# A change to a kernel

A Trainium2 kernel in raw Bass. Each change is traced through the code before it is run; then its result is given, and at the end why.

## The inputs

From the reference program:

~~~python
D_MODEL = 1024
BATCH = 1
SEQ = 1024
DEPTH = 2
DEC_BATCH = 1
DEC_SEQ = 32
PAST_LEN = 1024
CHUNK = 64
HEAD_DIM = 64
A_HEADS = 8
A_KV = 2
A_GROUP = A_HEADS // A_KV
IDX_HEADS = 4
IDX_DIM = 64
IDX_SCALE = (IDX_DIM ** -0.5) * (IDX_HEADS ** -0.5)
TOPK_MAX = 256
Q_BLOCK = 128
B_HEADS = 4
B_KV = 1
B_GROUP = B_HEADS // B_KV
WINDOW = 128
WIN_CHUNKS = WINDOW // CHUNK
M_HEADS = 4
N_MEM = 256
ROPE_THETA = 10000.0
EPS = 1e-6
A_W = A_HEADS * HEAD_DIM
B_W = B_HEADS * HEAD_DIM
M_W = M_HEADS * HEAD_DIM
MIX_W = A_W + B_W + M_W
IN_WIDTHS = (A_W, A_KV * HEAD_DIM, A_KV * HEAD_DIM, IDX_HEADS * IDX_DIM, IDX_DIM, IDX_HEADS,
             B_W, B_KV * HEAD_DIM, B_KV * HEAD_DIM, M_W, MIX_W)
IN_W = sum(IN_WIDTHS)
kernel_name = "hybrid_stream_dsa_swa_sink_mem_step"
_drawn_inputs = setup_inputs
def setup_inputs(seed: int = 0) -> dict:
    key = jax.random.key(seed)
    ks = jax.random.split(key, 18)
    f32 = jnp.float32
    nrm = lambda k, shape, scale: (jax.random.normal(k, shape, f32) * scale).astype(f32)
    return {
        "x_prompt": nrm(ks[0], (BATCH, SEQ, D_MODEL), 1.0),
        "x_sample": nrm(ks[1], (DEC_BATCH, DEC_SEQ, D_MODEL), 1.0),
        "mem_prompt": nrm(ks[2], (BATCH, N_MEM, D_MODEL), 1.0),
        "cache_a_k": nrm(ks[3], (DEPTH, DEC_BATCH, PAST_LEN, A_KV, HEAD_DIM), 1.0),
        "cache_a_v": nrm(ks[4], (DEPTH, DEC_BATCH, PAST_LEN, A_KV, HEAD_DIM), 1.0),
        "cache_idx_k": nrm(ks[5], (DEPTH, DEC_BATCH, PAST_LEN, IDX_DIM), 1.0),
        "cache_swa_k": nrm(ks[6], (DEPTH, DEC_BATCH, WINDOW, B_KV, HEAD_DIM), 1.0),
        "cache_swa_v": nrm(ks[7], (DEPTH, DEC_BATCH, WINDOW, B_KV, HEAD_DIM), 1.0),
        "cache_mem_k": nrm(ks[8], (DEPTH, DEC_BATCH, N_MEM, M_HEADS, HEAD_DIM), 1.0),
        "cache_mem_v": nrm(ks[9], (DEPTH, DEC_BATCH, N_MEM, M_HEADS, HEAD_DIM), 1.0),
        "g_norm": 1.0 + nrm(ks[10], (DEPTH, D_MODEL), 0.01),
        "w_in": nrm(ks[11], (DEPTH, D_MODEL, IN_W), D_MODEL ** -0.5),
        "sink": nrm(ks[12], (DEPTH, B_HEADS), 0.5),
        "g_mem": 1.0 + nrm(ks[13], (DEPTH, D_MODEL), 0.01),
        "w_mem_kv": nrm(ks[14], (DEPTH, D_MODEL, 2 * M_W), D_MODEL ** -0.5),
        "w_out": nrm(ks[15], (DEPTH, MIX_W, D_MODEL), MIX_W ** -0.5),
        "g_final": 1.0 + nrm(ks[16], (D_MODEL,), 0.01),
    }
def setup_inputs(seed=0):
    import zlib
    import numpy as np
    out = dict(_drawn_inputs(seed))
    spreads = {}
    factors = {'g_norm': 5.248, 'sink': 8.0, 'g_mem': 5.55, 'g_final': 5.716}
    for name, (base, spread) in spreads.items():
        noise = np.random.default_rng([zlib.crc32(name.encode()), seed]).standard_normal(out[name].shape)
        drawn = base * np.exp(spread * noise) if base else spread * noise
        out[name] = __import__('jax').numpy.asarray(drawn.astype(out[name].dtype))
    for name, factor in factors.items():
        out[name] = (out[name] * factor).astype(out[name].dtype)
    return out
~~~

## The kernel

This version passes the check below. Parts that the changes do not touch are left out, as marked.

~~~python
from contextlib import ExitStack
import concourse.bass as bass
from concourse import mybir
ALU = mybir.AluOpType
ACT = mybir.ActivationFunctionType
F32 = mybir.dt.float32
BF16 = mybir.dt.bfloat16
U32 = mybir.dt.uint32
I32 = mybir.dt.int32
AX_X = mybir.AxisListType.X
P = 128
D_MODEL = 1024
KD = D_MODEL // P
SEQ, DEC, PAST, N_MEM, DEPTH = 1024, 32, 1024, 256, 2
CHUNK, HD = 64, 64
NT = SEQ // P
SMP = NT
TILES = NT + 1
NTOK = SEQ + DEC
ROWS = [P] * NT + [DEC]
A_HEADS, A_KV, IDX_HEADS, B_HEADS, M_HEADS = 8, 2, 4, 4, 4
TOPK = min(256, SEQ // 4)
assert TOPK == min(256, (PAST + DEC) // 4)
SM_SCALE = HD ** -0.5
IDX_SCALE = HD ** -0.5 * IDX_HEADS ** -0.5
EPS = 1e-6
NEG = -3.0e38
C_AQ, C_AK, C_AV, C_IQ, C_IK, C_IW, C_BQ, C_BK, C_BV, C_MQ, C_GATE, C_END = (
    0, 512, 640, 768, 1024, 1088, 1092, 1348, 1412, 1476, 1732, 2756)
R_IQ, R_AK, R_IK, R_BQ, R_BK, R_END = 0, 256, 384, 512, 768, 896
NKEYS = [P * (t + 1) for t in range(NT)] + [PAST + DEC]
KEY_OFF = [sum(NKEYS[:t]) for t in range(TILES + 1)]
SEARCHED = [t for t in range(TILES) if NKEYS[t] > TOPK]
NS = len(SEARCHED)
SLOT = [0, 2, 1, 3]
SAMPLE_PARTS = {"KEYS": [(0, 0, 256), (0, 256, 512), (1, 0, 196), (1, 196, 452)],
                "QUERIES": [(0, 0, 256), (0, 256, 512), (1, 0, 256)]}
NORMS = TILES + N_MEM // P
# ... lines 39 to 45 left out
    t, kind, _ = item
# ... lines 47 to 70 left out
    at, early = [[] for _ in range(last[len(ITEMS) - 1] + 1)], []
    for i in range(1, len(ITEMS)):
        units, before = score_steps(i), buffer_of(i)[1]
# ... lines 74 to 80 left out
def attention_steps():
# ... lines 82 to 84 left out
        for i, _ in groups:
# ... lines 86 to 103 left out
        t, kind, kv = ITEMS[q[1]]
# ... lines 105 to 116 left out
    steps, waiting, mixes = [("EXTRA",)] + early, [], []
    for b, groups in enumerate(plan):
        steps += out[b] + masks[b] + [("ADD",) + s[1:] for s in out[b]]
        steps += scores[b]
        for i, g in groups:
            if ITEMS[i][0] == 0 and g == 0:
                steps.append(("DIVIDE", i))
            steps.append(("PT", i, g))
        steps += mixes
        mixes = []
        for s in products(plan[b - 1]) if b else []:
            (mixes if s[0] == "MIX" and s[2] else steps).append(s)
# ... lines 129 to 135 stand in the diff
        if last == "PT" != s[0]:
            order += scores
            scores = []
        if s[0] == "QK" and s[1]:
# ... lines 140 to 144 left out
def buffer_of(i):
    same = [n for n, it in enumerate(ITEMS) if (it[1] == "A") == (ITEMS[i][1] == "A")]
    at = same.index(i)
    return at % 2, same[at - 2] if at >= 2 else None
# ... lines 149 to 155 stand in the diff
        if t:
            steps.append(("KEYS_T", t - 1))
        steps += index[2:3]
        if t >= TILES - CACHE_GROUPS:
            steps.append(("CACHE", t - TILES + CACHE_GROUPS))
# ... lines 161 to 180 left out
def numbered(steps):
    score, turn, att = {}, {}, {}
# ... lines 183 to 195 left out
ITEMS = item_list()
# ... lines 197 to 208 left out
def turn_use(step, q=0):
    return TURN_USE[step + (("q", q),)]
def hybrid_stream_kernel(nc, x_prompt, x_sample, mem_prompt, cache_a_k, cache_a_v, cache_idx_k,
# ... lines 212 to 215 left out
    with ExitStack() as ctx:
        def sb(name, shape, dt=F32):
            return ctx.enter_context(nc.sbuf_tensor(name, shape, dt))
        first_sem = []
        def sem(name):
            s = ctx.enter_context(nc.semaphore(name))
            first_sem.append(s)
            return s
# ... lines 224 to 228 left out
        rope_sb = sb("rope_sb", [P, TILES, 128])
        window_mask = sb("window_mask", [P, 2 * P])
        no_mask = sb("no_mask", [P, 2 * P])
# ... lines 232 to 238 stand in the diff
        hT = sb("hT", [P, KD * NTOK])
        hT_v = hT[:, :].rearrange("p (k n) -> p k n", k=KD)
        prob_a = [hT[:, 4224 * b:4224 * (b + 1)] for b in range(2)]
        w_slot = [sb(f"w_slot{i}", [P, KD, 512]) for i in range(2)]
        query_mem = sb("query_mem", [P, 4 * NTOK])
# ... lines 244 to 257 left out
        bias = sb("bias", [P, KEY_OFF[TILES]])
# ... lines 259 to 263 left out
        x_sb = [g[:, 0:D_MODEL] for g in gate_raw]
        mem_wk = w_slot[1][:, :, 256:512]
        mem_wv = [x[:, :].rearrange("p (k n) -> p k n", k=4) for x in x_sb]
        prob_bm = [sb(f"prob_bm{b}", [P, 4 * 256]) for b in range(2)]
        work = sb("work", [P, 7744])
        relu_sb = [work[:, 1056 * b:1056 * (b + 1)] for b in range(2)]
        prob_t = [work[:, 2112 + 512 * b:2624 + 512 * b] for b in range(3)] + [sb("prob_t3", [P, 512])[:, :]]
# ... lines 271 to 276 stand in the diff
        index_relu = [prob_bm[b][:, :] for b in range(2)]
        signs = [work[:, 3648 + 528 * c:4176 + 528 * c].bitcast(BF16) for c in range(len(BY_ACT))]
        cache_k_sb = work[:, 3648:4672].rearrange("p (b n) -> p b n", b=NT)
        cache_i_sb = work[:, 4672:5696].rearrange("p (b n) -> p b n", b=NT)
        cache_w_sb = work[:, 5696:5824]
# ... lines 282 to 288 left out
        sink_arg = [sb(f"sink_arg{b}", [P, B_HEADS]) for b in range(2)]
        inv_sum = [sb(f"inv_sum{b}", [P, 32]) for b in range(2)]
        inv_turned = [[sb(f"inv_turned{b}_{bm}", [P, 32]) for bm in range(2)] for b in range(2)]
        norm_sb = sb("norm_sb", [P, KD, P])
        top = [sb(f"top{b}", [P, 8]) for b in range(4)]
        neg_top = [sb(f"neg_top{b}", [P, 4]) for b in range(4)]
        found, bit, trial, flips, kept = (sb(n, [P, NS], U32) for n in ("found", "bit", "trial", "flips", "kept"))
# ... lines 296 to 302 stand in the diff
        x_loaded = [sem(f"x_loaded{b}") for b in range(2)]
# ... lines 304 to 306 left out
        w_loaded = [sem(f"w_loaded{i}") for i in range(2)]
# ... lines 308 to 310 left out
        square_done = sem("square_done")
        mean_done = sem("mean_done")
        rstd_done = sem("rstd_done")
        x_normed = sem("x_normed")
# ... lines 315 to 351 left out
        def scores_taken(eng, step):
            u = SCORE_USE[step]
            eng.wait_ge(score_free[u % 2], u // 2 + 1)
        def turn_made(eng, step, q=0):
            eng.wait_ge(turn_full, turn_use(step, q) + 1)
        def turn_taken(eng, step, q=0):
            g = turn_use(step, q)
            eng.wait_ge(turn_free[g % 2], g // 2 + 1)
        def probs_written(eng, i, j):
            eng.wait_ge(prob_done, QK_DONE.index((i, j)) + 1)
# ... lines 362 to 375 left out
        def x_rows(t, layer=DEPTH):
            if layer == 0:
                return x_prompt[0, t * P:(t + 1) * P, :] if t < SMP else x_sample[0]
            return x_dram[t * P:t * P + ROWS[t], :]
        def x_parts(t, layer=DEPTH):
            if t < SMP:
                return [(x_sb[t % 2][:, :], x_rows(t, layer))]
            return [(x_sb[t % 2][DEC * j:DEC * (j + 1), 0:256], x_rows(t, layer)[:, 256 * j:256 * (j + 1)])
                    for j in range(4)]
        def rope_rows(ops, eng, x, w, heads, r, t, seq, before, done):
# ... lines 386 to 390 left out
            ops.tensor_tensor(w[:, :, 0:half], x[:, :, half:HD], table(HD, HD + half), ALU.mult).then_inc(seq, 1)
            ops.tensor_tensor(w[:, :, half:HD], x[:, :, 0:half], table(HD + half, 2 * HD), ALU.mult
                              ).then_inc(seq, 1)
            eng.wait_ge(seq, before + 2)
# ... lines 395 to 415 stand in the diff
                for i, t in enumerate(SEARCHED):
                    nc.gpsimd.memset(quota[:, i:i + 1], float(2 * TOPK - NKEYS[t]) if t in BY_ACT else float(TOPK))
                nc.gpsimd.memset(window_mask[:, :], 0.0).then_inc(start_made, 1)
                pool.wait_ge(start_made, 2)
                nc.gpsimd.affine_select(out=ident[:, :], in_=ident[:, :], compare_op=ALU.not_equal, fill=1.0,
                                        base=0, pattern=[[-1, P]], channel_multiplier=1).then_inc(start_made, 1)
                pool.wait_ge(start_made, 3)
                nc.gpsimd.memset(window_mask[0:CHUNK, 2 * P - CHUNK:], NEG).then_inc(start_made, 1)
# ... lines 424 to 429 stand in the diff
                def _(sp):
                    def w_cols(slot, c0, c1):
                        sp.dma_start(w_slot[slot][:, :, 0:c1 - c0],
# ... lines 433 to 457 stand in the diff
                        sp.dma_start(cache_i_sb[:, :, HD * c:HD * (c + 1)],
                                     cache_idx_k[layer, 0].rearrange("(b p) d -> p b d", p=P)
                                     ).then_inc(cache_loaded, 16)
                        sp.dma_start(cache_w_sb[:, HD * c:HD * (c + 1)],
                                     cache_swa_k[layer, 0].rearrange("p h d -> p (h d)")).then_inc(cache_loaded, 16)
                    sp.dma_start(cache_m_sb, cache_mem_k[layer, 0].rearrange(rows, p=P)).then_inc(cache_loaded, 16)
                    def kv_store(t):
# ... lines 465 to 469 left out
                        at = slice(t * P, (t + 1) * P) if t < SMP else slice(0, DEC)
                        sp.dma_start(a_k[layer, 0, at].rearrange(flat), k[0:r, R_AK:R_AK + P]).then_inc(done, 16)
                        sp.dma_start(a_v[layer, 0, at].rearrange(flat), a_v_sb[0:r, t if t < SMP else NT + 8, :]
                                     ).then_inc(done, 16)
                        sp.dma_start(i_k[layer, 0, at], k[0:r, R_IK:R_IK + HD]).then_inc(done, 16)
                        if t >= NT - 1:
                            b_k, b_v = (p_swa_k, p_swa_v) if t < SMP else (s_swa_k, s_swa_v)
                            at = slice(0, P) if t < SMP else slice(P - DEC, P)
                            sp.dma_start(b_k[layer, 0, at].rearrange(flat), k[0:r, R_BK:R_BK + HD]).then_inc(done, 16)
                            sp.dma_start(b_v[layer, 0, at].rearrange(flat),
                                         b_v_sb[0:r, t if t < SMP else NT + 1, :]).then_inc(done, 16)
# ... lines 481 to 499 left out
                    sp.dma_start(s_swa_k[layer, 0, 0:P - DEC], cache_swa_k[layer, 0, DEC:P]).then_inc(mem_stored, 16)
                    sp.dma_start(s_swa_v[layer, 0, 0:P - DEC], cache_swa_v[layer, 0, DEC:P]).then_inc(mem_stored, 16)
# ... lines 502 to 537 left out
                    def tile_load(t):
                        if t < 2:
                            for b in range(2):
                                sp.wait_ge(gate_stored[b], 16 * sum(gate_stores(f) for f in range(b, KD, 2)))
# ... lines 542 to 544 left out
                        for tile, rows in x_parts(t, layer):
                            sp.dma_start(tile, rows).then_inc(x_loaded[t % 2], 16)
# ... lines 547 to 549 left out
                    def norm_turn(t, bm):
# ... lines 551 to 558 left out
                        for u in range(2):
                            src = rows[4 * u:4 * u + 4, :].rearrange("(a k) q -> a k q", a=1)
                            sp.dma_start(norm_sb[HD * u:HD * (u + 1), 4 * bm:4 * bm + 4, 0:r],
                                         src.broadcast_to([HD, 4, r])).then_inc(norm_loaded[bm], 16)
# ... lines 563 to 570 left out
                    for t in range(1, TILES):
                        norm_turn(t, 1)
                        norm_turn(t, 0)
# ... lines 574 to 580 stand in the diff
                    sp.wait_ge(mem_stored, 16 * 6)
                @block.tensor
                def _(pe):
# ... lines 584 to 588 left out
                    def turn(step, q, blocks, pitch=P):
                        g = turn_use(step, q)
                        if g >= 2:
                            pe.wait_ge(turn_free[g % 2], g // 2)
                        flat = turn_ps[g % 2].rearrange("p k n -> p (k n)")
                        for i, src in enumerate(blocks):
                            r, c = src.shape[0], src.shape[1]
                            last = nc.tensor.transpose(flat[0:c, pitch * i:pitch * i + r], src, ident[0:r, 0:r])
                        last.then_inc(turn_full, 1)
# ... lines 598 to 604 left out
                    def project(out, cols, lhs, w, done=None):
                        for k in range(KD):
                            last = nc.tensor.matmul(out[:, 0:cols], lhs(k), w[:, k, 0:cols],
                                                    start=(k == 0), stop=(k == KD - 1))
                        return last
                    for step in STEPS:
                        kind = step[0]
# ... lines 612 to 620 stand in the diff
                                pe.wait_ge(cache_loaded, 16 * 6)
                            if c < 4:
# ... lines 623 to 629 left out
                        elif kind == "MEM":
# ... lines 631 to 634 left out
                            out, lhs = score_buffer(step), lambda k: memhT[:, k, m * P:(m + 1) * P]
# ... lines 636 to 640 left out
                        elif kind == "MEM_T":
                            m = step[1]
                            scores_taken(pe, ("MEM", m))
                            turn(step, 0, [mem_k_sb[m][:, P * j:P * (j + 1)] for j in range(2)])
                        elif kind in ("KEYS", "QUERIES"):
                            t = step[1]
# ... lines 647 to 663 stand in the diff
                            f = step[1]
                            if f == 0:
# ... lines 666 to 672 stand in the diff
                            for c, o in enumerate(gate_banks(f)):
                                for k in range(KD):
                                    last = nc.tensor.matmul(o, w[:, k, :], hT_v[:, k, THIRD * c:THIRD * (c + 1)],
                                                            start=(k == 0), stop=(k == KD - 1))
# ... lines 677 to 803 left out
                def _(act):
# ... lines 805 to 813 left out
                    for step in scalar_order(STEPS):
                        kind = step[0]
                        if kind == "COUNT":
                            counted += 1
                            act.wait_ge(trial_ready, counted)
                            for c, t in enumerate(BY_ACT):
                                r, i = ROWS[t], SEARCHED.index(t)
                                ins = nc.scalar.activation(signs[c][0:r, 0:NKEYS[t]], bias[0:r, KEY_OFF[t]:KEY_OFF[t + 1]],
                                                           ACT.Sign, bias=neg_trial[0:r, i:i + 1],
                                                           accum_out=count[0:r, i:i + 1])
                            ins.then_inc(act_counted, 1)
# ... lines 825 to 833 stand in the diff
                            c = step[1]
                            bank, free = turned(step)
                            if c < 4:
                                dst = akT if c < 2 else ikT
                                dst = dst[:, SEQ + 512 * (c % 2):SEQ + 512 * (c % 2 + 1)].rearrange("p (g n) -> p g n", g=4)
# ... lines 839 to 841 left out
                            else:
                                ins = nc.scalar.copy(bkT[:, SEQ:SEQ + P], bank[:, 0, :])
                            ins.then_inc(free, 1)
                        elif kind == "MEM":
# ... lines 846 to 852 stand in the diff
                        elif kind == "MEM_T":
# ... lines 854 to 859 stand in the diff
                            ps, free = scores(step)
# ... lines 861 to 863 left out
                            second = 512 - C_IK
                            def put(dst, c0, c1):
                                if t == SMP:
                                    slot, at = (0, c0 - C_AK) if c1 <= C_IK else (1, c0 - C_IK)
# ... lines 868 to 870 left out
                                c0, c1 = (c0 - C_AK, c1 - C_AK) if c1 <= C_IK else (c0 + second, c1 + second)
# ... lines 872 to 933 left out
                        elif kind == "QK":
# ... lines 935 to 940 left out
                            act.wait_ge(neg_top_done, QK_DONE.index((i, j)) + 1)
                            if what == "A":
                                pair = j // chunks_of(i)
                                for u in range(A_KV):
                                    head, neg = 2 * u + pair, neg_b[0:r, 2 * pair + u:2 * pair + u + 1]
                                    p, col = prob[0:r, 1056 * head:1056 * head + NKEYS[t]], sum_cols(i, head)
                                    ins = nc.scalar.activation(p, p, ACT.Exp, bias=neg, scale=SM_SCALE,
                                                               accum_out=sums[t % 2][0:r, col:col + 1])
# ... lines 949 to 953 left out
                            for slot in range(4):
                                at, col = slice(256 * slot, 256 * slot + w), sum_cols(i, slot)
                                ins = nc.scalar.activation(prob[0:r, at], prob[0:r, at],
                                                           ACT.Exp, bias=neg_b[0:r, slot:slot + 1], scale=SM_SCALE,
                                                           accum_out=sums[t % 2][0:r, col:col + 1])
# ... lines 959 to 967 left out
                @block.gpsimd
                def _(pool):
                    for step in STEPS:
                        kind = step[0]
# ... lines 972 to 990 stand in the diff
                            pool.wait_ge(gate_loaded[t % 2], 16 * (t // 2 + 1))
                            pool.wait_ge(norm_loaded[bm], 32 * t)
                            nc.gpsimd.tensor_tensor(gate_sb[t % 2][:, k, 0:r], gate_sb[t % 2][:, k, 0:r],
                                                    norm_sb[:, k, 0:r], ALU.mult).then_inc(gate_scaled[bm], 1)
                @block.vector
                def _(dve):
# ... lines 997 to 1062 left out
                    def search_step(i, before, base, per_step):
# ... lines 1064 to 1072 left out
                        for c, t in enumerate(SEARCHED):
                            if t not in BY_ACT:
                                linked(nc.vector.tensor_scalar(tie_a[0:ROWS[t], 0:NKEYS[t]], scored(c),
                                                               value[0:ROWS[t], c:c + 1], None, ALU.is_ge, ALU.add,
                                                               accum_out=count[0:ROWS[t], c:c + 1]))
# ... lines 1078 to 1085 left out
                    for step in STEPS:
                        kind = step[0]
# ... lines 1088 to 1101 stand in the diff
                                       memhT[:, 4 * q:4 * q + 4, (n - TILES) * P:(n - TILES + 1) * P])
                                g = gamma[:, int(n >= TILES), 4 * q:4 * q + 4].rearrange("p (k a) -> p k a", a=1)
                                nc.vector.tensor_tensor(dst, bank[:, :, 0:r], g.broadcast_to([P, 4, r]), ALU.mult
                                                        ).then_inc(free, 1)
# ... lines 1106 to 1111 stand in the diff
                            rope_rows(nc.vector, dve, x, w, R_END // HD, r, t, dve_seq, order.n, rope_done)
                            order.n += 3
                            w, w_abs, w_neg, w_sign = (a[0:r, t, :] for a in (iw, iw_abs, iw_neg, iw_sign))
                            link(nc.vector.tensor_scalar(w_neg, w, -IDX_SCALE, None, ALU.mult))
# ... lines 1116 to 1144 left out
                        elif kind == "TOPK":
                            for b in range(2):
                                dve.wait_ge(kv_stored[b], 16 * kv_dmas(b, TILES))
                            for t in range(TILES):
                                if t not in SEARCHED:
                                    s = bias[:, KEY_OFF[t]:KEY_OFF[t + 1]]
# ... lines 1151 to 1156 stand in the diff
                            i, j = step[1:]
# ... lines 1158 to 1163 stand in the diff
                            if what == "A":
                                pair, c = j // chunks_of(i), j % chunks_of(i)
                                n, k0, at, top_at = NKEYS[t], KEY_OFF[t], 512 * c, 2 * pair
                                w = min(512, n - at)
# ... lines 1168 to 1177 left out
                                if n > 1024:
                                    at, c = 1024, 0
# ... lines 1180 to 1187 left out
                                nc.vector.tensor_scalar(neg_b[0:r, top_at:top_at + 2],
                                                        top_b[0:r, 4 * c + top_at:4 * c + top_at + 2], -SM_SCALE, None,
                                                        ALU.mult).then_inc(neg_top_done, 1)
# ... lines 1191 to 1194 left out
                            for slot in range(4):
                                at = slice(256 * slot, 256 * slot + w)
                                ins = nc.vector.tensor_tensor_reduce(
                                    prob[0:r, at], ps[0:r, at], mask, 1.0, -3.4e38, ALU.add, ALU.max,
                                    top_b[0:r, slot:slot + 1])
# ... lines 1200 to 1209 stand in the diff
                                                        ).then_inc(neg_top_done, 1)
                        elif kind == "EXTRA":
                            ps, free = scores(step)
                            signal(nc.vector.tensor_copy(extra_sb[:, :, :], ps[0:DEC, :].rearrange(
                                "p (g n) -> p g n", g=2)[:, :, 0:4 * DEC]), free, SCORE_USE[step] // 2 + 1)
                        elif kind == "SCALE":
# ... lines 1216 to 1225 left out
                            at = slice(8 * bm, 8 * bm + 8)
                            link(nc.vector.reciprocal(inv_sum[b][0:r, at], sums[b][0:r, at]))
                            signal(nc.vector.transpose(inv_turned[b][bm][0:r, :], inv_sum[b][0:r, :]), inv_made[bm], t)
                        elif kind == "DIVIDE":
                            i = step[1]
                            t, what, _ = ITEMS[i]
# ... lines 1232 to 1234 left out
                            if what == "B":
                                for u in range(2):
                                    at = slice(cols[2 * u], cols[2 * u] + 2)
# ... lines 1238 to 1240 left out
                            for u in range(2):
                                at = slice(cols[2 * u], cols[2 * u] + 2)
                                ins = nc.vector.reciprocal(inv_sum[t][0:r, at], sums[t][0:r, at])
                            link(ins)
                            for slot in range(4):
                                at = (1056 if what == "A" else 256) * slot
# ... lines 1247 to 1258 left out
                        elif kind == "MIX":
# ... lines 1260 to 1262 left out
                            dve.wait_ge(pv_done, ATT_GROUP[(i, len(groups_of(ITEMS[i])) - 1)] + 1)
# ... lines 1264 to 1272 left out
                            nc.vector.tensor_tensor(mixed_t[b][:, k, 0:r], (out_bm_ps if bm else out_a_ps)[:, :, 0:r],
                                                    gate_sb[b][:, k, 0:r], ALU.mult
                                                    ).then_inc(mixed_bm if bm else mixed_a, 1)
                        elif kind == "ADD":
# ... lines 1277 to 1283 stand in the diff
                                                        ALU.add).then_inc(free, 1)
                                continue
                            nc.vector.tensor_tensor(x_sb[t % 2][0:r, cols], ps[0:r, 0:512], x_sb[t % 2][0:r, cols],
                                                    ALU.add).then_inc(free, 1)
# ... lines 1288 to 1294 left out
        with nc.Block() as block:
            @block.sync
            def _(sp):
                sp.dma_start(g_final_sb, g_final.rearrange("(a n) -> a n", a=1).broadcast_to([P, D_MODEL])
                             ).then_inc(params_loaded, 16)
                for t in range(TILES):
                    sp.dma_start(last_x[t][0:ROWS[t], :], x_rows(t)).then_inc(last_loaded[t], 16)
                for t in range(TILES):
                    sp.wait_ge(x_added, t + 1)
                    dst = y_prompt[0, t * P:(t + 1) * P, :] if t < SMP else y_sample[0]
                    sp.dma_start(dst, last_x[t][0:ROWS[t], :]).then_inc(x_stored[t % 2], 16)
                for b in range(2):
                    sp.wait_ge(x_stored[b], 16 * len(range(b, TILES, 2)))
            @block.scalar
            def _(act):
                for t in range(TILES):
                    r = ROWS[t]
                    act.wait_ge(last_loaded[t], 16)
                    if t:
                        act.wait_ge(square_done, t)
                    nc.scalar.activation(square_out[0:r, :], last_x[t][0:r, :], ACT.Square,
                                         accum_out=sumsq[0:r, t:t + 1]).then_inc(square_done, 1)
            @block.gpsimd
            def _(pool):
                for t in range(TILES):
                    r = ROWS[t]
                    pool.wait_ge(square_done, t + 1)
                    nc.gpsimd.tensor_scalar(meansq[0:r, t:t + 1], sumsq[0:r, t:t + 1], 1.0 / D_MODEL, EPS,
                                            ALU.mult, ALU.add).then_inc(mean_done, 1)
                    pool.wait_ge(mean_done, t + 1)
                    nc.gpsimd.tensor_tensor(rstd[0:r, t:t + 1], meansq[0:r, t:t + 1], half_neg[0:r, 0:1],
                                            ALU.pow).then_inc(rstd_done, 1)
            @block.vector
            def _(dve):
                dve.wait_ge(params_loaded, 16)
                for t in range(TILES):
                    r = ROWS[t]
                    dve.wait_ge(rstd_done, t + 1)
                    nc.vector.scalar_tensor_tensor(out=last_x[t][0:r, :], in0=last_x[t][0:r, :],
                                                   scalar=rstd[0:r, t:t + 1], in1=g_final_sb[0:r, :],
                                                   op0=ALU.mult, op1=ALU.mult).then_inc(x_added, 1)
# ... lines 1336 to 1371 left out
~~~

## The check

Each version is built for the chip and then run in the instruction-level simulator with its race detector on. The run must end, and the outputs must be finite and agree with the reference within bounds. A version can fail by a data race, a semaphore race, a deadlock, NaN or inf, wrong values, a read of memory that it has not written, or a refusal by the build. The simulator fills memory that was never written with NaN and refuses most reads of bytes that still belong to an earlier tile.

## Change 1, to the kernel above

~~~diff
--- before.py
+++ after.py
@@ -129,7 +129,7 @@
         steps += waiting
         waiting = [d for q in scores[b] for d in divisors(q)]
     steps += mixes + waiting + products(plan[-1])
-    return steps + [s for t, c in ((NT - 1, 1), (SMP, 0)) for s in (("OUT", t, c), ("ADD", t, c))]
+    return steps + [("HEAD", 0), ("HEAD", 1)] + [s for t, c in ((NT - 1, 1), (SMP, 0)) for s in (("OUT", t, c), ("ADD", t, c))]
 def scalar_order(steps):
     order, scores, last = [], [], None
     for s in steps:
@@ -149,7 +149,7 @@
 def index_steps(t):
     return [("INDEX", t, hp, c) for hp in range(IDX_HEADS // 2) for c in range(-(-NKEYS[t] // 512))]
 def plan():
-    steps = [("SQUARE", 0), ("SQUARE", 1), ("NORM", 0), ("NORM", 1)]
+    steps = [("NORM", 0), ("NORM", 1)]
     for t in range(TILES):
         index = index_steps(t - 2) if t - 2 in SEARCHED else []
         steps += [("SQUARE", t + 2), ("KEYS", t)] + index[0:1] + [("NORM", t + 2)] + index[1:2]
@@ -232,7 +232,7 @@
         half_neg = sb("half_neg", [P, 16])
         one = sb("one", [P, 1])
         gamma = sb("gamma", [P, 2, KD])
-        sink_sb = sb("sink_sb", [P, B_HEADS])
+        sinks = [sb(f"sink_sb{b}", [P, B_HEADS]) for b in range(DEPTH)]
         sumsq = sb("sumsq", [P, 16])
         meansq = sb("meansq", [P, 16])
         rstd = sb("rstd", [P, 16])
@@ -271,6 +271,9 @@
         gate_sb = [work[:, 3648 + 1024 * b:4672 + 1024 * b].rearrange("p (k n) -> p k n", k=KD) for b in range(2)]
         mixed_t = [work[:, 5696 + 1024 * b:6720 + 1024 * b].rearrange("p (k n) -> p k n", k=KD) for b in range(2)]
         raw = [work[:, R_END * b:R_END * (b + 1)] for b in range(2)]
+        head_x = [work[:, D_MODEL * n:D_MODEL * (n + 1)] for n in range(2)]
+        head_w = bias[:, 0:KD * 512].rearrange("p (k n) -> p k n", k=KD)
+        head_square = bias[:, KD * 512:KD * 512 + 512].bitcast(BF16)
         raw_turned = work[:, 2112:2112 + R_END]
         query_raw = [work[:, 2112 + 768 * b:2880 + 768 * b] for b in range(2)]
         query_turned = work[:, 5696:6208]
@@ -296,7 +299,16 @@
         count, quota, margin, least, need = (sb(n, [P, NS]) for n in ("count", "quota", "margin", "least", "need"))
         neg_trial = sb("neg_trial", [P, NS])
         start_made = sem("start_made")
+        scales_made = sem("scales_made")
         rope_loaded = sem("rope_loaded")
+        sink_loaded = [sem(f"sink_loaded{b}") for b in range(DEPTH)]
+        head_params = [sem(f"head_params{b}") for b in range(DEPTH)]
+        head_loaded = [[sem(f"head_loaded{b}_{n}") for n in range(2)] for b in range(DEPTH)]
+        head_w_loaded = [[sem(f"head_w_loaded{b}_{i}") for i in range(2)] for b in range(DEPTH)]
+        head_squared = sem("head_squared")
+        head_mean = sem("head_mean")
+        head_rstd = sem("head_rstd")
+        head_normed = sem("head_normed")
         last_loaded = [sem(f"last_loaded{t}") for t in range(TILES)]
         first_sem.clear()
         params_loaded = sem("params_loaded")
@@ -395,21 +407,63 @@
             ops.tensor_tensor(x, x, table(0, HD), ALU.mult).then_inc(seq, 1)
             eng.wait_ge(seq, before + 3)
             ops.tensor_tensor(x, x, w, ALU.add).then_inc(done, 1)
+        def head_loads(sp, layer):
+            for n in range(2):
+                sp.dma_start(head_x[n], x_rows(n, layer)).then_inc(head_loaded[layer][n], 16)
+        def gamma_loads(sp, layer):
+            with nc.allow_non_contiguous_dma("per-feature scales, one per partition"):
+                for i, scales in enumerate((g_norm, g_mem)):
+                    sp.dma_start(gamma[:, i, :], scales[layer].rearrange("(k p) -> p k", p=P)
+                                 ).then_inc(head_params[layer], 16)
+        def sink_loads(sp, layer):
+            for h in range(B_HEADS):
+                sp.dma_start(sinks[layer][:, SLOT[h]:SLOT[h] + 1],
+                             sink[layer, h:h + 1].rearrange("(a n) -> a n", a=1).broadcast_to([P, 1])
+                             ).then_inc(sink_loaded[layer], 16)
+        def head_cols(sp, layer, i, dst):
+            c0, c1 = ((C_AK, C_IK), (C_IK, C_MQ))[i]
+            sp.dma_start(dst[:, :, 0:c1 - c0], w_in[layer, :, c0:c1].rearrange("(k p) n -> p k n", p=P)
+                         ).then_inc(head_w_loaded[layer][i], 16)
+        def head_squares(act, layer, n):
+            act.wait_ge(head_loaded[layer][n], 16)
+            if 2 * layer + n:
+                act.wait_ge(head_squared, 2 * layer + n)
+            nc.scalar.activation(head_square, head_x[n], ACT.Square, accum_out=sumsq[:, n:n + 1]
+                                 ).then_inc(head_squared, 1)
+        def head_rstds(pool, layer, n):
+            at = 2 * layer + n + 1
+            pool.wait_ge(head_squared, at)
+            nc.gpsimd.tensor_scalar(meansq[:, n:n + 1], sumsq[:, n:n + 1], 1.0 / D_MODEL, EPS, ALU.mult, ALU.add
+                                    ).then_inc(head_mean, 1)
+            pool.wait_ge(head_mean, at)
+            nc.gpsimd.tensor_tensor(rstd[:, n:n + 1], meansq[:, n:n + 1], half_neg[:, 0:1], ALU.pow
+                                    ).then_inc(head_rstd, 1)
+        def head_scales(dve, layer, n):
+            dve.wait_ge(head_rstd, 2 * layer + n + 1)
+            nc.vector.tensor_scalar(head_x[n], head_x[n], rstd[:, n:n + 1], None, ALU.mult).then_inc(head_normed, 1)
         with nc.Block() as block:
             @block.sync
             def _(sp):
-                sp.dma_start(rope_sb[:, 0:NT, :], rope_table[0:SEQ, :].rearrange("(t p) c -> p t c", p=P)
-                             ).then_inc(rope_loaded, 16)
-                sp.dma_start(rope_sb[0:DEC, SMP, :], rope_table[SEQ:NTOK, :]).then_inc(rope_loaded, 16)
-                sp.wait_ge(rope_loaded, 32)
+                head_loads(sp, 0)
+                gamma_loads(sp, 0)
+                head_cols(sp, 0, 0, w_slot[0])
+            @block.scalar
+            def _(act):
+                act.wait_ge(scales_made, 1)
+                for n in range(2):
+                    head_squares(act, 0, n)
+            @block.vector
+            def _(dve):
+                for n in range(2):
+                    head_scales(dve, 0, n)
             @block.gpsimd
             def _(pool):
+                nc.gpsimd.memset(sumsq[:, :], 1.0).then_inc(scales_made, 1)
+                nc.gpsimd.memset(half_neg[:, :], -0.5).then_inc(scales_made, 1)
                 nc.gpsimd.memset(ident[:, :], 0.0).then_inc(start_made, 1)
-                nc.gpsimd.memset(half_neg[:, :], -0.5)
                 nc.gpsimd.memset(no_mask[:, :], 0.0)
                 nc.gpsimd.memset(one[:, :], 1.0)
                 nc.gpsimd.memset(iw[:, :, :], 0.0)
-                nc.gpsimd.memset(sumsq[:, :], 1.0)
                 nc.gpsimd.memset(count[:, :], 0.0)
                 for b in range(2):
                     nc.gpsimd.memset(inv_sum[b][:, :], 0.0)
@@ -424,6 +478,9 @@
                 pool.wait_ge(start_made, 4)
                 nc.gpsimd.memset(window_mask[CHUNK:P, 0:CHUNK], NEG).then_inc(start_made, 1)
                 pool.wait_ge(start_made, 5)
+                pool.wait_ge(scales_made, 2)
+                for n in range(2):
+                    head_rstds(pool, 0, n)
         for layer in range(DEPTH):
             with nc.Block() as block:
                 @block.sync
@@ -433,25 +490,20 @@
                                      w_in[layer, :, c0:c1].rearrange("(k p) n -> p k n", p=P)
                                      ).then_inc(w_loaded[slot], 16)
                     def x_load(n):
-                        if n >= 2:
+                        if n >= 4:
                             turn_made(sp, ("NORM", n - 2), 1)
                         src = x_rows(n, layer) if n < TILES else mem_prompt[0, (n - TILES) * P:(n - TILES + 1) * P, :]
                         sp.dma_start(x_sb[n % 2][0:norm_rows(n), :], src).then_inc(x_loaded[n % 2], 16)
-                    with nc.allow_non_contiguous_dma("per-feature scales, one per partition"):
-                        sp.dma_start(gamma[:, 0, :], g_norm[layer].rearrange("(k p) -> p k", p=P)
-                                     ).then_inc(params_loaded, 16)
-                        sp.dma_start(gamma[:, 1, :], g_mem[layer].rearrange("(k p) -> p k", p=P)
-                                     ).then_inc(params_loaded, 16)
-                    x_load(0)
-                    x_load(1)
-                    for h in range(B_HEADS):
-                        sp.dma_start(sink_sb[:, SLOT[h]:SLOT[h] + 1],
-                                     sink[layer, h:h + 1].rearrange("(a n) -> a n", a=1).broadcast_to([P, 1])
-                                     ).then_inc(params_loaded, 16)
-                    w_cols(0, C_AK, C_IK)
-                    w_cols(1, C_IK, C_MQ)
                     x_load(2)
                     x_load(3)
+                    if layer == 0:
+                        head_cols(sp, 0, 1, w_slot[1])
+                        sp.dma_start(rope_sb[:, 0:NT, :], rope_table[0:SEQ, :].rearrange("(t p) c -> p t c", p=P)
+                                     ).then_inc(rope_loaded, 16)
+                        sp.dma_start(rope_sb[0:DEC, SMP, :], rope_table[SEQ:NTOK, :]).then_inc(rope_loaded, 16)
+                        sink_loads(sp, 0)
+                    else:
+                        w_cols(0, C_AK, C_IK)
                     rows = "(b p) h d -> p b (h d)"
                     sp.dma_start(cache_k_sb, cache_a_k[layer, 0].rearrange(rows, p=P)).then_inc(cache_loaded, 16)
                     for c in range(2):
@@ -574,7 +626,16 @@
                         x_store(t - 1)
                         if t + 1 < TILES:
                             tile_load(t + 1)
+                        if t == NT - 1 and layer + 1 < DEPTH:
+                            scores_taken(sp, ("QK", ITEMS.index((SMP, "A", 0)), 0))
+                            head_loads(sp, layer + 1)
+                            turn_taken(sp, ("NORM", NORMS - 1), 1)
+                            gamma_loads(sp, layer + 1)
+                            sink_loads(sp, layer + 1)
+                            head_cols(sp, layer + 1, 0, head_w)
                     x_store(SMP)
+                    if layer + 1 < DEPTH:
+                        head_cols(sp, layer + 1, 1, w_slot[1])
                     for b in range(2):
                         sp.wait_ge(x_stored[b], 16 * sum(len(x_parts(t)) for t in range(b, TILES, 2)))
                         sp.wait_ge(kv_stored[b], 16 * kv_dmas(b, TILES))
@@ -612,9 +673,13 @@
                         if kind == "NORM":
                             n = step[1]
                             r = norm_rows(n)
-                            pe.wait_ge(x_normed, n + 1)
+                            if n >= 2:
+                                pe.wait_ge(x_normed, n - 1)
+                            else:
+                                pe.wait_ge(head_normed, 2 * layer + n + 1)
+                            x = x_sb[n % 2] if n >= 2 else head_x[n]
                             for q in range(2):
-                                turn(step, q, [x_sb[n % 2][0:r, P * k:P * (k + 1)] for k in range(4 * q, 4 * q + 4)])
+                                turn(step, q, [x[0:r, P * k:P * (k + 1)] for k in range(4 * q, 4 * q + 4)])
                         elif kind == "CACHE":
                             c = step[1]
                             if c == 0:
@@ -647,17 +712,22 @@
                             r, stage = ROWS[t], ("KEYS", "QUERIES").index(kind)
                             for q in range(2):
                                 turn_taken(pe, ("NORM", t), q)
-                            pe.wait_ge(w_loaded[0], 16 * (stage + 1))
+                            w0 = head_w if layer and kind == "KEYS" and t < 4 else w_slot[0]
+                            if stage or w0 is w_slot[0] and layer:
+                                pe.wait_ge(w_loaded[0], 16 * (stage + min(layer, 1)))
+                            else:
+                                pe.wait_ge(head_w_loaded[layer][0], 16)
+                            w1_loaded = (w_loaded[1], 16 * stage) if stage else (head_w_loaded[layer][1], 16)
                             out = score_buffer(step)
                             lhs = lambda k: hT_v[:, k, t * P:t * P + r]
                             if t == SMP:
-                                pe.wait_ge(w_loaded[1], 16 * (stage + 1))
+                                pe.wait_ge(*w1_loaded)
                                 project_sample(out, lhs, [lambda k, s=s, c0=c0, c1=c1: w_slot[s][:, k, c0:c1]
                                                           for s, c0, c1 in SAMPLE_PARTS[kind]]
                                                ).then_inc(score_full, 1)
                                 continue
-                            project(out[0:r, 0:512], 512, lhs, w_slot[0])
-                            pe.wait_ge(w_loaded[1], 16 * (stage + 1))
+                            project(out[0:r, 0:512], 512, lhs, w0)
+                            pe.wait_ge(*w1_loaded)
                             cols = (C_MQ - C_IK, C_GATE - C_MQ)[stage]
                             project(out[0:r, 512:1024], cols, lhs, w_slot[1]).then_inc(score_full, 1)
                         elif kind == "GATE":
@@ -666,7 +736,7 @@
                                 pe.wait_ge(gate_w0_loaded, 16)
                             else:
                                 for b in range(1 if f < 4 else 2):
-                                    pe.wait_ge(w_loaded[b], 16 * 3)
+                                    pe.wait_ge(w_loaded[b], 16 * (3 if layer and b == 0 else 2))
                             score_buffer(step)
                             at = P * (f % 4)
                             w = w_slot[f // 4][:, :, at:at + P] if f else gate_w0
@@ -825,9 +895,9 @@
                         elif kind == "SQUARE":
                             n = step[1]
                             r = norm_rows(n)
-                            act.wait_ge(x_loaded[n % 2], 16 * (n // 2 + 1))
-                            if n:
-                                act.wait_ge(square_done, n)
+                            act.wait_ge(x_loaded[n % 2], 16 * (n // 2))
+                            if n > 2:
+                                act.wait_ge(square_done, n - 2)
                             nc.scalar.activation(square_out[0:r, :], x_sb[n % 2][0:r, :], ACT.Square,
                                                  accum_out=sumsq[0:r, n:n + 1]).then_inc(square_done, 1)
                         elif kind == "CACHE":
@@ -846,7 +916,7 @@
                             m = step[1]
                             ps, free = scores(step)
                             if m == 0:
-                                act.wait_ge(square_done, NORMS)
+                                act.wait_ge(square_done, NORMS - 2)
                             nc.scalar.copy(mem_k_sb[m], ps[:, 0:256])
                             ins = nc.scalar.copy(mv_sb[:, 0, m, :], ps[:, 256:512])
                             ins.then_inc(free, 1)
@@ -854,6 +924,8 @@
                             m = step[1]
                             bank, free = turned(step)
                             nc.scalar.copy(mkT[:, 0, :, m * P:(m + 1) * P], bank[:, 0:2, :]).then_inc(free, 1)
+                        elif kind == "HEAD" and layer + 1 < DEPTH:
+                            head_squares(act, layer + 1, step[1])
                         elif kind == "KEYS":
                             t = step[1]
                             r, b = ROWS[t], t % 2
@@ -972,19 +1044,23 @@
                         if kind == "SQUARE":
                             n = step[1]
                             r = norm_rows(n)
-                            pool.wait_ge(square_done, n + 1)
+                            pool.wait_ge(square_done, n - 1)
                             nc.gpsimd.tensor_scalar(meansq[0:r, n:n + 1], sumsq[0:r, n:n + 1], 1.0 / D_MODEL, EPS,
                                                     ALU.mult, ALU.add).then_inc(mean_done, 1)
-                            pool.wait_ge(mean_done, n + 1)
+                            pool.wait_ge(mean_done, n - 1)
                             nc.gpsimd.tensor_tensor(rstd[0:r, n:n + 1], meansq[0:r, n:n + 1], half_neg[0:r, 0:1],
                                                     ALU.pow).then_inc(rstd_done, 1)
                         elif kind == "QUERIES":
                             t = step[1]
                             r = ROWS[t]
+                            if layer == 0 and t == 0:
+                                pool.wait_ge(rope_loaded, 32)
                             scores_taken(pool, ("QUERIES", t))
                             q = query_raw[t % 2][0:r, 0:512].rearrange("p (h d) -> p h d", d=HD)
                             w = query_turned[0:r, :].rearrange("p (h d) -> p h d", d=HD)
                             rope_rows(nc.gpsimd, pool, q, w, A_HEADS, r, t, pool_seq, 3 * t, query_roped)
+                        elif kind == "HEAD" and layer + 1 < DEPTH:
+                            head_rstds(pool, layer + 1, step[1])
                         elif kind == "GATE_SCALE":
                             t, bm = step[1:]
                             r, k = ROWS[t], slice(4 * bm, 4 * bm + 4)
@@ -1088,14 +1164,14 @@
                         if kind == "SQUARE":
                             n = step[1]
                             r = norm_rows(n)
-                            dve.wait_ge(rstd_done, n + 1)
+                            dve.wait_ge(rstd_done, n - 1)
                             nc.vector.tensor_scalar(x_sb[n % 2][0:r, :], x_sb[n % 2][0:r, :], rstd[0:r, n:n + 1], None,
                                                     ALU.mult).then_inc(x_normed, 1)
                         elif kind == "NORM":
                             n = step[1]
                             r = norm_rows(n)
                             if n == 0:
-                                dve.wait_ge(params_loaded, 16 * (2 + B_HEADS))
+                                dve.wait_ge(head_params[layer], 32)
                             for q in range(2):
                                 bank, free = turned(step, q)
                                 dst = (hT_v[:, 4 * q:4 * q + 4, n * P:n * P + r] if n < TILES else
@@ -1106,6 +1182,8 @@
                         elif kind == "ROPE":
                             t = step[1]
                             r = ROWS[t]
+                            if layer == 0 and t == 0:
+                                dve.wait_ge(rope_loaded, 32)
                             scores_taken(dve, ("KEYS", t))
                             x = raw[t % 2][0:r, :].rearrange("p (h d) -> p h d", d=HD)
                             w = raw_turned[0:r, :].rearrange("p (h d) -> p h d", d=HD)
@@ -1151,6 +1229,8 @@
                                     link(nc.vector.memset(s, 0.0))
                                     link(nc.vector.memset(s[0:CHUNK, NKEYS[t] - CHUNK:], NEG))
                             top_k()
+                        elif kind == "HEAD" and layer + 1 < DEPTH:
+                            head_scales(dve, layer + 1, step[1])
                         elif kind == "MASK":
                             mask_part(*step[1:])
                         elif kind == "QK":
@@ -1158,6 +1238,8 @@
                             t, what, g = ITEMS[i]
                             r = ROWS[t]
                             prob, top_b, neg_b = item_buffers(i)
+                            if t == 0 and what == "B":
+                                dve.wait_ge(sink_loaded[layer], 16 * B_HEADS)
                             ps, free = scores(step)
                             if j == 0 and buffer_of(i)[1] is not None:
                                 probs_turned(dve, buffer_of(i)[1])
@@ -1200,10 +1282,10 @@
                             signal(ins, free, SCORE_USE[step] // 2 + 1)
                             if what == "B":
                                 link(nc.vector.scalar_tensor_tensor(out=top_b[0:r, 0:4], in0=top_b[0:r, 0:4],
-                                                                    scalar=SM_SCALE, in1=sink_sb[0:r, :],
+                                                                    scalar=SM_SCALE, in1=sinks[layer][0:r, :],
                                                                     op0=ALU.mult, op1=ALU.max))
                                 link(nc.vector.tensor_scalar(neg_b[0:r, :], top_b[0:r, 0:4], -1.0, None, ALU.mult))
-                                nc.vector.tensor_tensor(sink_arg[t % 2][0:r, :], sink_sb[0:r, :], neg_b[0:r, :], ALU.add
+                                nc.vector.tensor_tensor(sink_arg[t % 2][0:r, :], sinks[layer][0:r, :], neg_b[0:r, :], ALU.add
                                                         ).then_inc(neg_top_done, 1)
                             else:
                                 nc.vector.tensor_scalar(neg_b[0:r, :], top_b[0:r, 0:4], -SM_SCALE, None, ALU.mult
@@ -1277,7 +1359,7 @@
                             t, c = step[1:]
                             r, cols = ROWS[t], slice(512 * c, 512 * (c + 1))
                             ps, free = scores(("OUT", t, c))
-                            loads = len(range(t % 2, NORMS, 2)) + t // 2 + len(x_parts(t))
+                            loads = len(range(t % 2, NORMS, 2)) - 1 + t // 2 + len(x_parts(t))
                             dve.wait_ge(x_loaded[t % 2], 16 * loads)
                             if t == SMP:
                                 nc.vector.tensor_tensor(x_sb[t % 2][:, 0:256], ps[:, 0:256], x_sb[t % 2][:, 0:256],
~~~

### Trace

1. Hunks in order.
- `attention_steps`: adds `("HEAD", 0)`, `("HEAD", 1)` before the last two OUT/ADD pairs.
- `plan`: drops SQUARE 0 and 1.
- Buffers: `sinks` per layer; `head_x` = `work[0:1024]`, `[1024:2048]`; `head_w` = `bias[0:4096]`; `head_square` = `bias[4096:4608]` as BF16.
- Semaphores: `scales_made`, `sink_loaded`, `head_*`, all made before `first_sem.clear()`.
- Helpers and first block: loads, squares, rstd and scaling for tiles 0 and 1 of layer 0; rope loads leave it.
- Layer sync: `x_load` guard becomes `n >= 4`; loads reordered; prefetch for the next layer at `t == NT - 1` and after `x_store(SMP)`.
- PE: NORM source, KEYS/QUERIES/GATE weight counts.
- Act, Pool, Vector: square counts less two, HEAD branches, rope/sink/gamma waits, ADD load count less one.

2. Square counts. The loop emits `("SQUARE", t + 2)` for t = 0..8, so n = 2..10, nine squares. Act waits `square_done >= n - 2` only when n > 2: n=3 wants 1, n=6 wants 4, n=10 wants 8, each the number issued before. Pool wants `n - 1`: 1 at n=2, 9 at n=10. Vector's `rstd_done` and PE's `x_normed` use `n - 1` as well. MEM wants `NORMS - 2` = 9. All agree.

3. x loads. `x_loaded[n % 2]` for n=2 is the first on parity 0, and `16 * (n // 2)` gives 16; n=3 gives 16; n=10 gives 80, the fifth of 2,4,6,8,10. ADD uses `len(range(...)) - 1`: 6-1 = 5 for even, 5-1 = 4 for odd. Correct. Does `x_load(2)` lack a guard it needs? `x_sb[0]` now has no earlier reader in the layer, since NORM 0 reads `head_x[0]`; n=4 waits on `("NORM", 2)`, whose PE transposes read that slot. The slot is free at layer entry because the previous block waits on `x_stored`.

4. First block. Act waits `scales_made >= 1`. Both increments come from consecutive Pool memsets; could the second supply the 1? The increment fires on completion of all eight cores, and each core serves the instructions in its order, so the memset of `sumsq` cannot finish after the one behind it. Pool waits 2 before reading `half_neg`. Squares: `head_squared` waits 1 before n=1; Pool waits 1 then 2; `head_mean` separates the two Pool ops; `head_rstd` gates Vector; `head_normed` reaches 2. Layer 0's NORM wants 1 and 2. `head_square` is 512 words, 1024 BF16 elements, matching `head_x[n]`.

5. Weight counts, layer 0. `w_slot[0]` keys columns come through `head_w_loaded[0][0]`, `w_slot[1]` through `head_w_loaded[0][1]`. QUERIES wait 16*(1+0) on `w_loaded[0]` and 16 on `w_loaded[1]`; GATE wants 16*2 on each. Layer 1: `w_cols(0, C_AK, C_IK)` adds one on slot 0, so KEYS t>=4 want 16, QUERIES 32, GATE 48; slot 1 stays at 16 and 32. KEYS t<4 take `head_w` after `head_w_loaded[1][0]`. The `stage or w0 is w_slot[0] and layer` parse gives exactly this. Widths are 512 and 452, within 512. Each matches.

6. `head_x` against `raw` within a layer. `raw[0]` is `work[0:896]`, `raw[1]` is 896:1792, both over `head_x`. Act writes `raw[0]` only after KEYS 0's `score_full`; PE issues NORM 0 and NORM 1 before KEYS 0, and the Trainium skill's TensorE page says matmuls finish in program order, transposes being matmuls. So both transposes have read `head_x`. `raw_turned` begins at 2112, cache buffers at 3648: disjoint.

7. `head_w` against the index scores. Key offsets are 0, 128, 384, 768, and so on. The first searched tile is 2 and its INDEX step appears at t=4, after KEYS 4 in PE order; results reach `bias` only after that matmul, so KEYS 0..3 have finished reading `bias[0:4096]`. Tiles 0 and 1 get memsets in TOPK, later still.

8. Prefetch in layer 0. Does `head_w` overwrite a live mask? KEY_OFF[8] = 128*(1+...+8) = 4608, so `head_w` and `head_square` end exactly where the sample's bias begins. The wait `scores_taken(sp, ("QK", ITEMS.index((SMP, "A", 0)), 0))` follows Vector's evacuation of that step. Vector is in order, so earlier tiles' QK reads are done if items run by ascending tile; `item_list` is left out, but the closing OUT list (NT-1, then SMP) fits it. Later sample chunks read only 4608:5664. `work[0:2048]` is below `prob_t` (2112) and `gate_sb` (3648), so printed attention buffers miss it; the placement of the mask scratch `tie_a` is not printed, though the sample's mask must precede its use.

9. Are x_dram rows 0..255 stored before `head_loads` reads them? Queue order does not put one DMA's write before a later DMA's read. At t=7 the queue has passed `tile_load(7)` and `tile_load(8)`, which reuse both `x_sb` slots after the stores of tiles 5 and 6; their waits sit in left-out lines 542 to 544. The untouched slot reuse rests on them.

10. Gamma: reloaded after `turn_taken(("NORM", 10), 1)`, the last reader. Layer 1 waits `head_params[1] >= 32`, two DMAs. Sinks: separate tensors, four DMAs, 64 wanted before the first B step's read. `w_slot[1]` is reloaded after `x_store(SMP)`, which follows the last ADD and thus the last OUT matmul. The persistent semaphores are made before `first_sem.clear()`, which takes them off the list, so in-flight increments survive the layer edge.

11. Deadlock? HEAD on Act needs `head_loads`, which needs `x_store(6)` and the sample QK. ADD(6,1) lies before HEAD, since only (7,1) and (SMP,0) outputs follow. Could QK(SMP, A) sit behind a sample MIX that needs `norm_turn(8)`, issued after this wait? Scores of a batch go before the products of the previous batch and bm mixes are delayed once more, so the QK comes first as far as the printed lines show. No cycle appears.

12. HEAD counts: layer 1 Act waits 2 then 3; Pool 3 then 4; Vector 3 then 4; PE wants `head_normed` 3 and 4. In the last layer the branch is false and nothing printed catches it. `sumsq[:, 0:2]` and `rstd[:, 0:2]` have no other user in a layer.

13. Rope: Vector and Pool each wait `rope_loaded >= 32` at tile 0 of layer 0, before their first `rope_rows`. `params_loaded` is used only by the final block, which wants its one 16.

14. Weighing: no printed line fails. The riskiest access is the load into `bias[0:4096]` and `work[0:2048]` during attention, closed by the `scores_taken` wait on the sample's first QK and the 4608 boundary. What remains is hidden item order and scratch placement. The forecast is a pass.

Verdict before the run: it passes the check (chance of passing: 77 in 100).

### Result

The version passed the check. It also gave the right result on a Trainium2 chip.

## Why change 1 passed

A near version failed with a semaphore race:

~~~text
SemaphoreRace: SP (I-131) increments semaphore 103:head_params0 from 32 to 48 and is not ordered after DVE (I-4250)'s wait for it >= 32, which can be met by SP (I-54) (incremented it to 16), SP (I-55) (incremented it to 32) and also by SP (I-55) (incremented it to 32) and this update: on hardware the wait may pass after either.
~~~

From that version to this one:

~~~diff
--- before.py
+++ after.py
@@ -302,4 +302,5 @@
         scales_made = sem("scales_made")
         rope_loaded = sem("rope_loaded")
+        sink_loaded = [sem(f"sink_loaded{b}") for b in range(DEPTH)]
         head_params = [sem(f"head_params{b}") for b in range(DEPTH)]
         head_loaded = [[sem(f"head_loaded{b}_{n}") for n in range(2)] for b in range(DEPTH)]
@@ -419,5 +420,5 @@
                 sp.dma_start(sinks[layer][:, SLOT[h]:SLOT[h] + 1],
                              sink[layer, h:h + 1].rearrange("(a n) -> a n", a=1).broadcast_to([P, 1])
-                             ).then_inc(head_params[layer], 16)
+                             ).then_inc(sink_loaded[layer], 16)
         def head_cols(sp, layer, i, dst):
             c0, c1 = ((C_AK, C_IK), (C_IK, C_MQ))[i]
@@ -1171,5 +1172,5 @@
                             r = norm_rows(n)
                             if n == 0:
-                                dve.wait_ge(head_params[layer], 16 * (2 if layer == 0 else 2 + B_HEADS))
+                                dve.wait_ge(head_params[layer], 32)
                             for q in range(2):
                                 bank, free = turned(step, q)
@@ -1238,4 +1239,6 @@
                             r = ROWS[t]
                             prob, top_b, neg_b = item_buffers(i)
+                            if t == 0 and what == "B":
+                                dve.wait_ge(sink_loaded[layer], 16 * B_HEADS)
                             ps, free = scores(step)
                             if j == 0 and buffer_of(i)[1] is not None:
~~~

The easiest place to break was the count that Vector waits for before it reads `gamma`. In this version `gamma_loads` issues two DMAs on `head_params[layer]`. The line `dve.wait_ge(head_params[layer], 32)` therefore asks for everything that semaphore ever receives. The four sink DMAs go to `sink_loaded[layer]`, and `dve.wait_ge(sink_loaded[layer], 16 * B_HEADS)` asks for all 64 before `sinks[layer]` is read.

The near version put both groups on `head_params[layer]`, 96 in all, while layer 0 waited for 32. Its message names `head_params0` going from 32 to 48, unordered with DVE's wait for 32. The third increment must be the first sink DMA.

The message gives the case: a wait must not be satisfiable by an increment that is ordered neither after the wait nor after the increments it counts. The Trainium skill's DMA page gives the physical reason. A DMA's 16 counts arrive in parts from engines that finish separately, so early counts from a sink load could complete 32 while part of `gamma` is missing. The near version's printed waits also asked for no sink count in layer 0. Neither chip effect was run on the near version. One semaphore per layer likewise keeps layer 1's prefetch out of layer 0's wait.

The trace in hindsight. The forecast was right. Step 10 decided the matter that the near version exposes: it recounts as 2 × 16 = 32 for `gamma` and 4 × 16 = 64 for the sinks, each the full total of its own semaphore. It did not state that an extra increment on the shared semaphore would be the danger. Steps 2, 3, 5 and 12 recount correctly, as does the 4608 boundary in step 8.

Steps 8, 9 and 11 rested on left-out lines: item order, `tie_a` placement, the slot waits in `tile_load`, and the batch plan. For this version in the simulator, the pass settles that no race or cycle came from them; the chip run shows only a right result.

To carry over. When DMA loads are moved earlier or split between blocks, list every DMA that increments each semaphore and check that each wait asks for the full total of the increments it counts, with no further increment that is ordered neither after the wait nor after the increments it counts. Loads first needed at different points want separate semaphores, unless the first wait asks for the total of all of them, or the later loads are ordered after the earlier ones or after the wait for them.
